# A change to a kernel

A Trainium2 kernel in raw Bass. Each change is traced through the code before it is run; then its result is given, and at the end why.

## The inputs

From the reference program:

~~~python
D_MODEL = 1024
BATCH = 1
SEQ = 512
DEPTH = 2
NSA_HEADS = 8
NSA_KV_GROUPS = 2
NSA_HPG = NSA_HEADS // NSA_KV_GROUPS
NSA_HEAD_DIM = 64
N_BRANCH = 3
CMP_BLOCK = 32
CMP_STRIDE = 16
CMP_HIDDEN = 256
SLC_BLOCK = 64
SLC_TOP_N = 16
WINDOW = 512
NSA_Q_BLOCK = 64
ROPE_THETA = 500000.0
ROPE_DIM = NSA_HEAD_DIM // 4
GDN_HEADS = 4
GDN_HEAD_DIM = 128
GDN_CONV = 4
GDN_CHUNK = 64
NSA_WIDTH = NSA_HEADS * NSA_HEAD_DIM
GDN_WIDTH = GDN_HEADS * GDN_HEAD_DIM
MIX_WIDTH = NSA_WIDTH + GDN_WIDTH
NSA_KV_WIDTH = N_BRANCH * 2 * NSA_KV_GROUPS * NSA_HEAD_DIM
NSA_GATE_WIDTH = NSA_HEADS * N_BRANCH
IN_SPLITS = (NSA_WIDTH, NSA_KV_WIDTH, NSA_GATE_WIDTH, 3 * GDN_WIDTH, GDN_HEADS, GDN_HEADS, GDN_WIDTH)
IN_WIDTH = sum(IN_SPLITS)
D_FF = 2816
FFN_CONV = 3
NORM_EPS = 1e-6
kernel_name = "hybrid_nsa_gdn_convffn_trunk"
_drawn_inputs = setup_inputs
def setup_inputs(seed: int = 0) -> dict:
    key = jax.random.key(seed)
    ks = jax.random.split(key, 24)
    f32 = jnp.float32
    def nrm(k, shape, scale):
        return scale * jax.random.normal(k, shape, f32)
    def gain(k, shape):
        return 1.0 + 0.02 * jax.random.normal(k, shape, f32)
    res = (2 * DEPTH) ** -0.5
    dt_init = jnp.exp(jax.random.uniform(ks[12], (DEPTH, GDN_HEADS), f32, math.log(1e-3), math.log(1e-1)))
    positions = (jax.random.randint(ks[1], (BATCH, 1), 0, 1024, jnp.int32)
                 + jnp.arange(SEQ, dtype=jnp.int32)[None, :])
    return {
        "x": nrm(ks[0], (BATCH, SEQ, D_MODEL), 1.0),
        "positions": positions,
        "attn_norm": gain(ks[2], (DEPTH, D_MODEL)),
        "w_in": nrm(ks[3], (DEPTH, D_MODEL, IN_WIDTH), D_MODEL ** -0.5),
        "nsa_q_norm": gain(ks[4], (DEPTH, NSA_HEAD_DIM)),
        "nsa_k_norm": gain(ks[5], (DEPTH, N_BRANCH, NSA_HEAD_DIM)),
        "cmp_pe": nrm(ks[6], (DEPTH, 2, CMP_BLOCK, NSA_HEAD_DIM), 0.1),
        "cmp_w1": nrm(ks[7], (DEPTH, 2, CMP_BLOCK * NSA_HEAD_DIM, CMP_HIDDEN), (CMP_BLOCK * NSA_HEAD_DIM) ** -0.5),
        "cmp_w2": nrm(ks[8], (DEPTH, 2, CMP_HIDDEN, NSA_HEAD_DIM), CMP_HIDDEN ** -0.5),
        "nsa_out_norm": gain(ks[9], (DEPTH, NSA_HEADS, NSA_HEAD_DIM)),
        "gdn_conv_w": nrm(ks[10], (DEPTH, GDN_CONV, 3 * GDN_WIDTH), GDN_CONV ** -0.5),
        "gdn_a_log": jnp.log(jax.random.uniform(ks[11], (DEPTH, GDN_HEADS), f32, 1.0, 16.0)),
        "gdn_dt_bias": dt_init + jnp.log(-jnp.expm1(-dt_init)),
        "gdn_out_norm": gain(ks[13], (DEPTH, GDN_HEAD_DIM)),
        "w_out": nrm(ks[14], (DEPTH, MIX_WIDTH, D_MODEL), res * MIX_WIDTH ** -0.5),
        "ffn_norm": gain(ks[15], (DEPTH, D_MODEL)),
        "w_up": nrm(ks[16], (DEPTH, D_MODEL, 2 * D_FF), D_MODEL ** -0.5),
        "ffn_conv_w": nrm(ks[17], (DEPTH, FFN_CONV, 2 * D_FF), FFN_CONV ** -0.5),
        "ffn_conv_b": nrm(ks[18], (DEPTH, 2 * D_FF), 0.01),
        "w_down": nrm(ks[19], (DEPTH, D_FF, D_MODEL), res * D_FF ** -0.5),
    }
def setup_inputs(seed=0):
    import zlib
    import numpy as np
    out = dict(_drawn_inputs(seed))
    spreads = {}
    factors = {'attn_norm': 3.416,
     'nsa_q_norm': 8.0,
     'nsa_k_norm': 8.0,
     'nsa_out_norm': 17.863,
     'gdn_out_norm': 8.0,
     'ffn_norm': 5.012,
     'ffn_conv_b': 8.0}
    for name, (base, spread) in spreads.items():
        noise = np.random.default_rng([zlib.crc32(name.encode()), seed]).standard_normal(out[name].shape)
        drawn = base * np.exp(spread * noise) if base else spread * noise
        out[name] = __import__('jax').numpy.asarray(drawn.astype(out[name].dtype))
    for name, factor in factors.items():
        out[name] = (out[name] * factor).astype(out[name].dtype)
    return out
~~~

## The kernel

This version passes the check below. Parts that the changes do not touch are left out, as marked.

~~~python
from contextlib import ExitStack
import concourse.bass as bass
from concourse import mybir
F32 = mybir.dt.float32
F32R = mybir.dt.float32r
BF16 = mybir.dt.bfloat16
I32 = mybir.dt.int32
ALU = mybir.AluOpType
ACT = mybir.ActivationFunctionType
AX = mybir.AxisListType
P = 128
D = 1024
T = 512
TT_ = T // P
KC = D // P
NH, DH, NG = 8, 64, 2
NQ = NH * DH
NKV = 3 * 2 * NG * DH
GH, GD, CH = 4, 128, 64
GW = GH * GD
BLK, STRIDE, HID = 32, 16, 256
FF = 2816
FK = FF // P
EPS = 1e-6
THETA, ROPE = 500000.0, 16
NEG = -1e30
PI = 3.1415925
C_Q, C_KV, C_G, C_QKV, C_AB, C_Z = 0, 512, 1280, 1304, 2840, 2848
PJ_W = NQ + NKV + NH * 3 + 2 * GH
PJ_G, PJ_A, PJ_B = 1280, 1304, 1308
PIECE = 2048
U_GQ, U_GK, U_GV, U_TAIL, U_KV, U_Q, U_Z, U_CK, U_CV, U_O0, U_UP, U_DN = 0, 1, 2, 3, 4, 5, 6, 7, 8, 9, 11, 22
N_UP, N_UNITS = 11, 28
N_PIECES = 2 * N_UNITS - 1
N_ITEMS = TT_ * 2 * NH
SIGNALS = dict(
    even_used=28, odd_used=27, hi_done=N_PIECES, split=N_PIECES, dense_done=3 * 20,
    squares=8, rstd=8, normed=8, params_free=1, hT_psum=24, h_hi=24, h_ready=24,
    proj_evac=28, gconv=12, gsilu=12, par_psum=1, par_ready=1,
    qk_squares=2, qk_rstd=2, q_ready=1, qkT_psum=6, qkT_ready=6, blkT_psum=2, blk_f32=2, blk_hi=2, blk_ready=2,
    hid_silu=2, hid_psum=1, hid_ready=1, cmp2_psum=1, stack_hi=1, q_stacked=1, k_stacked=1, kc_ss=1, kc_rstd=1, kc_ready=1, kcT_psum=1, kcT_ready=1, vc_ready=1,
    cs_psum=2, cs_shift=2, cs_exp=2, cp_ready=2, cpT_psum=2, cpT_ready=2, co_psum=4, o_init=4,
    s_psum=N_ITEMS, negmax=N_ITEMS, p_ready=N_ITEMS, pT_psum=N_ITEMS, pT_ready=N_ITEMS, pv_done=N_ITEMS, o_added=8,
    no_ss=TT_, no_rstd=TT_, o_final=1,
    ga_in=1, ga_exp=1, ga_out=1, gcum_psum=1, gcum_exp=1,
    raw_psum=12, raw_ev=4, rr_ready=4, vb_ready=4, decay_psum=4, dt_exp=4, forms=4, formsT_psum=16, formsT_ready=16,
    kk_psum=4, a_ready=4,
    lt_ready=12, y_psum=12, y_ready=10, xi_psum=8, xiT_psum=10, xi_ready=10, xiT_ready=12, uw_psum=4, uw_ready=4,
    s_ready=9, sg_ready=8, ws_psum=8, vn_ready=8, su_psum=8, oc_psum=8, og_ready=8, oss=4, orr=4, o_written=4,
    x_added=16, ffn_copied=44, ffn_conv=44, silu_ready=22, g_ready=22,
    g_hi_done=22, g_split=22, g_used=11, down_done=7,
)
LOOK_BACK = ("split", "even_used", "odd_used", "x_added", "ffn_conv", "params_free")
UNIT_STEPS = {U_KV: (1, 2, 4, 5, 6, 7), U_Q: (1, 2, 3, 4, 5, 6, 7), U_Z: (0, 1, 2, 3, 4, 5)}
def item_step(i):
    return i % 2 == 0 or i < 4
TILES = (0, 1, 2, 3)
def item(i):
    return TILES[i // (2 * NH)], i // NH % 2, i % NH
def pieces():
    return [(u, a) for u in range(N_UNITS) for a in range(2) if (u, a) != (N_UNITS - 1, 1)]
def loads_of(unit):
    return 2 if unit == U_TAIL or U_UP <= unit < U_DN else 1
def trunk(nc, depth, x, positions, attn_norm, w_in, nsa_q_norm, nsa_k_norm, cmp_pe, cmp_w1, cmp_w2, nsa_out_norm,
          gdn_conv_w, gdn_a_log, gdn_dt_bias, gdn_out_norm, w_out, ffn_norm, w_up, ffn_conv_w, ffn_conv_b, w_down, out):
    with ExitStack() as ctx:
        base = (nc.sbuf_base + 31) // 32 * 32
        top = [0]
        def at_word(name, shape, dt, word):
            return nc.alloc_sbuf_tensor_at(name, [P if shape[0] is None else shape[0]] + list(shape[1:]), dt,
                                           offset=base + 4 * word)
        def words(shape, dt=F32):
            n = 1
            for s in shape[1:]:
                n *= s
            return n if dt != BF16 else (n + 1) // 2
        def fixed(name, shape, dt=F32):
            t = at_word(name, shape, dt, top[0])
            top[0] += (words(shape, dt) + 7) // 8 * 8
            return t
        def zone(start, limit):
            pos = [start]
            def place(name, shape, dt=F32):
                t = at_word(name, shape, dt, pos[0])
                pos[0] += (words(shape, dt) + 7) // 8 * 8
                assert pos[0] <= limit, (name, pos[0], limit)
                return t
            return place
# ... lines 89 to 92 left out
        w_lo = fixed("w_lo", [P, 2, PIECE], F32R)
        q_stack = at_word("q_stack", [P, NH, T], F32R, W0)
        k_stack = at_word("k_stack", [P, 2, 2, NG, T], F32R, W0 + NH * T)
        xo = fixed("xo", [P, TT_, D])
        ident = fixed("ident", [P, P])
        ident_bf = fixed("ident_bf", [P, P], BF16)
# ... lines 99 to 102 left out
        after = fixed("after", [P, P])
# ... lines 104 to 126 left out
        END = (nc.sbuf_usable_end - base) // 4
# ... lines 128 to 149 left out
        A0 = Z1 - 4 * T
        c_prob = at_word("c_prob", [P, TT_, NH * 32], F32, A0)
        c_probT = at_word("c_probT", [P, TT_, 2 * P], F32, A0 + 1024)
        blk_hi = at_word("blk_hi", [P, 16, 64], F32R, A0)
# ... lines 154 to 169 left out
        aqkT = high("aqkT", [P, 2 * GH, CH])
        def of_tile(part, r):
            return qkvT[:, GH * part:GH * part + GH, r * P:(r + 1) * P]
        v_new, og, og_sq, state_g = (pj[:, i, 0:GW].rearrange("p (h d) -> p h d", h=GH) for i in range(4))
        state = pj[:, :, 512:512 + GD]
        def sm(lo, n, rows=P):
            return small[0:rows, lo:lo + n]
# ... lines 177 to 184 left out
        no_ss, no_rr = sm(544, 32), sm(576, 32)
# ... lines 186 to 188 left out
        inv_freq = sm(800, 8)
# ... lines 190 to 192 left out
        ps = [ctx.enter_context(nc.psum_tensor(f"bank{b}", [P, 512], F32)) for b in range(8)]
        sems = {n: ctx.enter_context(nc.semaphore(n)) for n in SIGNALS}
        const_ready = ctx.enter_context(nc.semaphore("const_ready"))
        rope_ready = ctx.enter_context(nc.semaphore("rope_ready"))
        rope_steps = ctx.enter_context(nc.semaphore("rope_steps"))
        x_loaded = ctx.enter_context(nc.semaphore("x_loaded"))
        pos_loaded = ctx.enter_context(nc.semaphore("pos_loaded"))
        par_loaded = ctx.enter_context(nc.semaphore("par_loaded"))
        bc_loaded = ctx.enter_context(nc.semaphore("bc_loaded"))
        raw_loaded = [ctx.enter_context(nc.semaphore(f"raw_loaded{i}")) for i in range(2)]
        pool_steps, sp_steps, pe_steps = (ctx.enter_context(nc.semaphore(n)) for n in ("pool_steps", "sp_steps", "pe_steps"))
        out_stored = ctx.enter_context(nc.semaphore("out_stored"))
        def sig(l, name, k):
            return sems[name], l * SIGNALS[name] + k + (SIGNALS[name] if name in LOOK_BACK else 0)
        def task_done(l, unit, j):
            before = 0
            for u in range(unit):
                before += 0 if u in (U_CK, U_CV) else 3
            if j == (0 if unit in (U_CK, U_CV) else 3):
                return sig(l, "odd_used", unit + 1)
            return sig(l, "dense_done", before + j + 1)
        loads_layer = [sum(loads_of(u) for u, a in pieces() if a == s) for s in range(2)]
        def piece_loaded(l, p):
            u, a = pieces()[p]
            n = sum(loads_of(v) for v, b in pieces() if b == a and v <= u)
            return raw_loaded[a], (l * loads_layer[a] + n) * 16
        def slot_free(l, p):
            u, a = pieces()[p]
            return sig(l, "odd_used" if a else "even_used", u)
        def kt_used(l, k):
            if k % 2 == 0:
                return sig(l, "g_used", k // 2 + 1)
            p = 2 * U_DN + k // 2
            return sig(l, "odd_used" if p % 2 else "even_used", p // 2 + 1)
        def over(ap, axis, n):
            a = ap.unsqueeze(axis)
            shape = list(a.shape)
            shape[axis] = n
            return a.broadcast_to(shape)
        def turned_bank(which, kc):
            return ps[kc if which == 0 else (kc + 4) % 8]
        def h4(ap):
            return ap.rearrange("p (h n) -> p h n", h=GH)
# ... lines 236 to 241 left out
        bc_q, bc_k = par_bc[:, 0:64], par_bc[:, 64:256].rearrange("p (b d) -> p b d", b=3)
        bc_no, bc_go = par_bc[:, 256:768], par_bc[:, 768:896]
        bc_al, bc_dt = par_bc[:, 896:900], par_bc[:, 900:904]
        block = ctx.enter_context(nc.Block())
        @block.sync
        def _(sp):
# ... lines 248 to 251 left out
            with sp.Fori(0, depth) as l:
                def load(p):
# ... lines 254 to 260 left out
                    if u in (U_GQ, U_GK, U_GV, U_KV, U_Q, U_Z):
                        col = {U_GQ: C_QKV, U_GK: C_QKV + GW, U_GV: C_QKV + 2 * GW, U_KV: C_KV, U_Q: C_Q, U_Z: C_Z}[u]
                        src = w_in[l].rearrange("(k p) n -> p k n", p=P)
                        parts = [(dst.rearrange("p (k n) -> p k n", k=4), src[:, 4 * a:4 * a + 4, col:col + 512])]
                    elif u == U_TAIL:
                        d = dst[:, 0:4 * 288].rearrange("p (k n) -> p k n", k=4)
                        src = w_in[l].rearrange("(k p) n -> p k n", p=P)[:, 4 * a:4 * a + 4, :]
                        parts = [(d[:, :, 0:280], src[:, :, 1024:1304]), (d[:, :, 280:288], src[:, :, C_AB:C_AB + 8])]
                    elif u in (U_CK, U_CV):
                        src = cmp_w1[l, u - U_CK].rearrange("(m p) n -> p m n", p=P)
                        parts = [(dst.rearrange("p (m n) -> p m n", m=8), src[:, 8 * a:8 * a + 8, :])]
                    elif u < U_UP:
                        c = (u - U_O0) * 512
                        src = w_out[l].rearrange("(k p) n -> p k n", p=P)
                        parts = [(dst.rearrange("p (k n) -> p k n", k=4), src[:, 4 * a:4 * a + 4, c:c + 512])]
                    elif u < U_DN:
                        c = (u - U_UP) * 256
                        src = w_up[l].rearrange("(k p) n -> p k n", p=P)[:, 4 * a:4 * a + 4, :]
# ... lines 279 to 294 left out
                        (2, 0, 44, ffn_conv_w[l, 2].rearrange("(r c) -> r c", c=P)),
                        (2, 44, 32, cmp_pe[l].rearrange("v (m s) d -> (v m) (s d)", s=2))]
                for b, r0, n, src in rows:
                    sp.dma_start(par_rows[r0:r0 + n, b, :], src).then_inc(par_loaded, 16)
                vecs = [(0, 64, nsa_q_norm[l]), (64, 192, nsa_k_norm[l].rearrange("b d -> (b d)")),
                        (256, 512, nsa_out_norm[l].rearrange("h d -> (h d)")), (768, 128, gdn_out_norm[l]),
                        (896, 4, gdn_a_log[l]), (900, 4, gdn_dt_bias[l])]
                for c, n, src in vecs:
                    sp.dma_start(par_bc[:, c:c + n], src.partition_broadcast(P)).then_inc(bc_loaded, 16)
                sp.dma_start(cmp_w2_sb[:, :, :, :], cmp_w2[l].rearrange("v (s p) d -> p v s d", p=P)).then_inc(bc_loaded, 16)
                for p in range(N_PIECES):
                    load(p)
            for t in range(TT_):
                sp.wait_ge(*sig(depth - 1, "x_added", 8 + 2 * t + 2))
                sp.dma_start(out[0, t * P:(t + 1) * P, :], x_res[:, t, :]).then_inc(out_stored, 16)
            sp.wait_ge(out_stored, 16 * TT_)
        N_PAR, N_BC = 7 * 16, 7 * 16
        @block.gpsimd
        def _(pool):
            for name in LOOK_BACK:
                pool.sem_inc(sems[name], SIGNALS[name])
            for t, v in ((ident, 0.0), (ident64, 0.0), (upto, 1.0), (sum_upto, 0.0), (after, 0.0), (chunk_rows, 0.0),
                         (level_mask, 0.0), (cmp_add, 0.0), (cmp_mul, 1.0), (minus_half, -0.5), (causal_bf, 0.0)):
                pool.memset(t[:], v)
            for i in range(ROPE // 2):
                pool.memset(inv_freq[:, i:i + 1], THETA ** (-2.0 * i / ROPE))
            pool.drain()
            pool.affine_select(out=ident[:, :], in_=ident[:, :], compare_op=ALU.not_equal, fill=1.0, base=0,
                               pattern=[[-1, P]], channel_multiplier=1)
            pool.affine_select(out=causal_bf[:, :], in_=causal_bf[:, :], compare_op=ALU.is_ge, fill=NEG, base=0,
                               pattern=[[-1, P]], channel_multiplier=1)
            for m, v in ((cmp_add, NEG), (cmp_mul, 0.0)):
                pool.affine_select(out=m[:, :, :], in_=m[:, :, :], compare_op=ALU.is_ge, fill=v, base=-(BLK - 1),
                                   pattern=[[P, TT_], [-STRIDE, 32]], channel_multiplier=1)
            for c in range(2):
                r = slice(CH * c, CH * c + CH)
                pool.drain()
                pool.affine_select(out=ident64[r, :], in_=ident64[r, :], compare_op=ALU.not_equal, fill=1.0, base=0,
                                   pattern=[[-1, CH]], channel_multiplier=1)
                pool.affine_select(out=upto[r, :], in_=upto[r, :], compare_op=ALU.is_ge, fill=0.0, base=0,
                                   pattern=[[1, CH]], channel_multiplier=-1)
                pool.memset(sum_upto[r, r], 1.0)
                pool.memset(after[r, r], 1.0)
                pool.memset(chunk_rows[r, c, :], 1.0)
                for k in range(6):
                    s = 1 << k
                    upper = level_mask[r, k, :].rearrange("p (b u s) -> p b u s", u=2, s=s)[:, :, 1, :]
# ... lines 342 to 363 left out
            pool.tensor_copy(ident_bf[:, :], ident[:, :])
            pool.drain().then_inc(const_ready, 1)
            def inverse_root(dst, src, n, rows, scale, done):
                pool.sem_inc(pool_steps, 1)
                pool.tensor_scalar(src, src, scale, EPS, ALU.mult, ALU.add)
                pool.drain()
                pool.tensor_tensor(dst, src, minus_half[0:rows, 0:n], ALU.pow).then_inc(sems[done], 1)
            with pool.Fori(0, depth) as l:
                def row_roots(which):
                    for t in range(TT_):
                        pool.wait_ge(*sig(l, "squares", 4 * which + t + 1))
                        inverse_root(rstd[:, t:t + 1], ssum[:, t:t + 1], 1, P, 1.0 / D, "rstd")
                row_roots(0)
                def deltanet():
                    def output_root(r):
                        pool.wait_ge(*sig(l, "oss", r + 1))
                        inverse_root(o_rr, o_ss, 4, P, 1.0 / GD, "orr")
                    for b in range(2):
# ... lines 382 to 390 left out
                        for n in range(4 * b, 4 * b + 4):
                            r, c = n // 2, n % 2
                            pool.wait_ge(*sig(l, "s_ready", n + 1))
                            whole = ex[:, 32 + 16 * c + 4 * r:32 + 16 * c + 4 * r + 4]
                            if n == 0:
# ... lines 396 to 412 left out
                for segment in range(1, 7):
# ... lines 414 to 416 left out
                    next(steps)
                for part in range(3):
                    next(steps, None)
                    if part == 0:
                        pool.wait_ge(*sig(l, "stack_hi", 1))
                        pool.sem_inc(pool_steps, 1)
# ... lines 423 to 429 left out
                for i in range(N_ITEMS):
                    if i >= 16 and i % 16 == 3:
                        pool.wait_ge(*sig(l, "no_ss", i // 16))
                        t = item(i - 16)[0]
                        inverse_root(no_rr[:, 8 * t:8 * t + 8], no_ss[:, 8 * t:8 * t + 8], 8, P, 1.0 / DH, "no_rstd")
                    if item_step(i):
                        next(steps, None)
                pool.wait_ge(*sig(l, "no_ss", TT_))
                last = slice(8 * TILES[-1], 8 * TILES[-1] + 8)
                inverse_root(no_rr[:, last], no_ss[:, last], 8, P, 1.0 / DH, "no_rstd")
                row_roots(1)
        @block.scalar
        def _(act):
# ... lines 443 to 446 left out
            with act.Fori(0, depth) as l:
                def split_hi(p):
                    if p >= N_PIECES:
                        return
                    act.wait_ge(*piece_loaded(l, p))
                    act.wait_ge(*slot_free(l, p))
                    n = 4 * 288 if p // 2 == U_TAIL else PIECE
                    act.activation(w_hi[:, p % 2, 0:n], raw[:, p % 2, 0:n], ACT.Copy).then_inc(sems["hi_done"], 1)
                def row_squares(t):
                    act.activation(xo[:, t, :], x_res[:, t, :], ACT.Square, accum_out=ssum[:, t:t + 1])
                    act.drain().then_inc(sems["squares"], 1)
                def h_round(which, gain):
                    for kc in range(KC):
                        act.wait_ge(*sig(l, "hT_psum", 8 * which + kc + 1))
                        bank = turned_bank(which, kc)
                        if gain is None:
                            act.activation(h_hi[:, kc, :], bank[:, :], ACT.Copy).then_inc(sems["h_hi"], 1)
                        else:
                            act.activation(h_hi[:, kc, :], bank[:, :], ACT.Copy,
                                           scale=gain[:, kc:kc + 1]).then_inc(sems["h_hi"], 1)
                act.wait_ge(x_loaded, 16 * TT_)
                for t in range(TT_):
# ... lines 469 to 513 left out
                def deltanet():
                    for b in range(2):
# ... lines 516 to 553 left out
                        for n in range(4 * b, 4 * b + 4):
# ... lines 555 to 557 left out
                            if c == 0 and r > 0:
                                act.wait_ge(*sig(l, "o_written", r))
                            src = h4(ps[6 + c][CH * (1 - c):CH * (1 - c) + CH, :])
                            act.activation(og[CH * c:CH * c + CH, :, :], src, ACT.Copy)
                            act.activation(og_sq[CH * c:CH * c + CH, :, :], src, ACT.Square)
                            act.drain().then_inc(sems["og_ready"], 1)
                            yield
                    yield
# ... lines 566 to 579 left out
                def keep_turned(i):
                    act.wait_ge(*sig(l, "qkT_psum", i + 1))
                    dst = qT[:, i, :] if i < 4 else kT[:, i - 4, :]
                    act.activation(dst, ps[i % 5][:, :], ACT.Copy).then_inc(sems["qkT_ready"], 1)
# ... lines 584 to 626 left out
                def exponentials(i):
                    n = (item(i)[0] + 1) * P
                    act.wait_ge(*sig(l, "negmax", i + 1))
                    if i >= 2:
                        act.wait_ge(*sig(l, "pT_psum", i - 1))
                    act.activation(prob[:, i % 2, 0:n], ps[i % 2][:, 0:n], ACT.Exp, bias=neg_max[:, i:i + 1],
                                   accum_out=row_sum[:, i:i + 1])
                    act.drain().then_inc(sems["p_ready"], 1)
                exponentials(0)
                for i in range(N_ITEMS):
# ... lines 637 to 655 left out
                def hidden_hi(k):
                    if k >= 2:
                        act.wait_ge(*kt_used(l, k - 2))
                    act.activation(g_hi[:, k % 2, :], g_mlp[:, k, :], ACT.Copy).then_inc(sems["g_hi_done"], 1)
# ... lines 660 to 683 left out
        def _(dve):
            def tt(o, a, b, op):
                return dve.tensor_tensor(o, a, b, op)
            dve.wait_ge(const_ready, 1)
            dve.wait_ge(pos_loaded, 16)
            dve.tensor_copy(pos_f, pos_i[:, :])
# ... lines 690 to 721 left out
            with dve.Fori(0, depth) as l:
                def split_lo(p):
                    if p >= N_PIECES:
                        return
                    n = 4 * 288 if p // 2 == U_TAIL else PIECE
                    dve.wait_ge(*sig(l, "hi_done", p + 1))
                    tt(w_lo[:, p % 2, 0:n], raw[:, p % 2, 0:n], w_hi[:, p % 2, 0:n], ALU.subtract).then_inc(sems["split"], 1)
                def normalize(which, t):
                    dve.wait_ge(*sig(l, "rstd", 4 * which + t + 1))
                    dve.tensor_scalar(xo[:, t, :], x_res[:, t, :], rstd[:, t:t + 1], None,
                                      ALU.mult).then_inc(sems["normed"], 1)
                def h_rest(which, gain):
                    for kc in range(KC):
                        dve.wait_ge(*sig(l, "h_hi", 8 * which + kc + 1))
                        bank = turned_bank(which, kc)
                        if gain is None:
                            tt(h_lo[:, kc, :], bank[:, :], h_hi[:, kc, :], ALU.subtract).then_inc(sems["h_ready"], 1)
                        else:
                            dve.scalar_tensor_tensor(out=h_lo[:, kc, :], in0=bank[:, :], scalar=gain[:, kc:kc + 1],
                                                     in1=h_hi[:, kc, :], op0=ALU.mult,
                                                     op1=ALU.subtract).then_inc(sems["h_ready"], 1)
# ... lines 743 to 788 left out
                def deltanet():
                    lanes = 2 * GH
                    def level(k):
                        tt(ltT[k % 2][:, :, :], akkT[:, :, :], over(level_mask[:, k, :], 1, lanes),
                           ALU.mult).then_inc(sems["lt_ready"], 1)
                    def lanes_of(bank):
                        return ps[bank][:, :].rearrange("p (k n) -> p k n", k=lanes)
                    def output_squares(r):
                        dve.wait_ge(*sig(l, "og_ready", 2 * r + 2))
                        dve.tensor_reduce(o_ss, og_sq, AX.X, ALU.add).then_inc(sems["oss"], 1)
                    def finish_tile(r):
                        dve.wait_ge(*sig(l, "orr", r + 1))
                        tt(og, og, over(o_rr, 2, GD), ALU.mult)
                        dve.drain()
                        tt(og, og, over(bc_go, 1, GH), ALU.mult)
                        dve.drain()
                        z = h4(xo[:, r, 512:1024])
                        tt(z, og, z, ALU.mult).then_inc(sems["o_written"], 1)
                    for b in range(2):
                        for r in (2 * b, 2 * b + 1):
# ... lines 809 to 869 left out
                        if b == 0:
                            dve.memset(state, 0.0).then_inc(sems["s_ready"], 1)
                        yield
                        yield
                        for n in range(4 * b, 4 * b + 4):
# ... lines 875 to 883 left out
                            dve.wait_ge(*sig(l, "sg_ready", n + 1))
                            tt(state, state_g, h4(ps[5][:, :]), ALU.add).then_inc(sems["s_ready"], 1)
                            if n % 4 == 2:
                                finish_tile(r - 1)
# ... lines 888 to 893 left out
                def heads(ap, n):
                    return ap.rearrange("p (h d) -> p h d", h=n)
                def q_of(t, n=2):
                    return pj[:, t:t + n, 0:512].rearrange("p t (h d) -> p t h d", h=NH)
                def k_of(b, t, n=2):
                    return pj[:, t:t + n, 512 + 256 * b:640 + 256 * b].rearrange("p t (g d) -> p t g d", g=NG)
                def over2(ap):
                    return lambda n: over(over(ap, 1, n), 1, 2)
# ... lines 902 to 945 left out
                for u in (U_KV, U_Q, U_Z):
                    for j in range(8):
                        if j == 3:
                            split_lo(2 * u + 2)
                        if j in UNIT_STEPS[u]:
                            next(steps)
# ... lines 952 to 955 left out
                    if u < U_Z:
                        split_lo(2 * u + 3)
                for _ in norms:
                    pass
                split_lo(2 * U_Z + 3)
                def blocks(kv):
                    dve.wait_ge(*sig(l, "blkT_psum", kv + 1))
# ... lines 963 to 981 left out
                blocks(1)
                split_lo(2 * U_CV)
                split_lo(2 * U_CV + 1)
                next(steps, None)
                next(steps, None)
# ... lines 987 to 1008 left out
                next(steps, None)
                c_all = c_prob[:, :, :].rearrange("p t (h n) -> p t h n", h=NH)
                for i in range(2):
                    cp, tiles = c_all[:, 2 * i:2 * i + 2, :, :], slice(2 * i, 2 * i + 2)
                    cm = c_max[:, 16 * i:16 * i + 16].rearrange("p (t h) -> p t h", t=2)
                    dve.wait_ge(*sig(l, "cs_psum", i + 1))
                    tt(cp, ps[i][:, :].rearrange("p (t h n) -> p t h n", t=2, h=NH), over(cmp_add[:, tiles, :], 2, NH), ALU.add)
                    dve.drain()
                    dve.tensor_reduce(cm, cp, AX.X, ALU.max)
                    dve.drain()
                    tt(cp, cp, over(cm, 3, 32), ALU.subtract).then_inc(sems["cs_shift"], 1)
                for i in range(2):
                    cp, tiles = c_all[:, 2 * i:2 * i + 2, :, :], slice(2 * i, 2 * i + 2)
                    dve.wait_ge(*sig(l, "cs_exp", i + 1))
                    tt(cp, cp, over(cmp_mul[:, tiles, :], 2, NH), ALU.mult).then_inc(sems["cp_ready"], 1)
                next(steps, None)
                dve.wait_ge(*sig(l, "stack_hi", 1))
                for g in range(NG):
                    rows, other = slice(DH * g, DH * g + DH), slice(DH * (1 - g), DH * (1 - g) + DH)
                    tt(q_stack[other, 4 * g:4 * g + 4, :], qT[rows, :, :], q_stack[rows, 4 * g:4 * g + 4, :], ALU.subtract)
                dve.drain().then_inc(sems["q_stacked"], 1)
                dve.drain()
                dve.tensor_reduce(c_sum.rearrange("p (t h) -> p t h", t=TT_), c_all, AX.X, ALU.add)
                dve.drain()
                dve.tensor_scalar(c_sum, c_sum, 1e-30, None, ALU.max)
                dve.drain()
                dve.reciprocal(c_coef, c_sum)
                dve.drain()
                for t in range(TT_):
                    cc = c_coef[:, 8 * t:8 * t + 8].rearrange("p (n g) -> p n g", g=NG)
                    tt(cc, cc, gate4[:, t, :, 0].rearrange("p (g n) -> p n g", g=NG), ALU.mult)
                dve.drain()
                next(steps, None)
                for t in range(TT_):
                    cc = c_coef[:, 8 * t:8 * t + 8].rearrange("p (n g) -> p n g", g=NG)
                    dve.wait_ge(*sig(l, "co_psum", t + 1))
                    tt(xo[:, t, 0:512].rearrange("p (g n d) -> p n g d", g=NG, d=DH),
                       ps[(4, 0, 1, 2)[t]][:, :].rearrange("p (n g d) -> p n g d", g=NG, d=DH), over(cc, 3, DH),
                       ALU.mult).then_inc(sems["o_init"], 1)
                next(steps, None)
                def add_branch(k):
                    t, b, _ = item(NH * k)
                    dve.reciprocal(coef, row_sum[:, 8 * k:8 * k + 8])
                    dve.drain()
                    tt(coef, coef, gate4[:, t, :, 1 + b], ALU.mult)
                    dve.drain()
                    dve.wait_ge(*sig(l, "pv_done", 8 * k + 8))
                    tt(heads(o_tmp[:, k % 2, :], NH), heads(ps[4][:, :], NH), over(coef, 2, DH),
                       ALU.mult).then_inc(sems["o_added"], 1)
                    dve.drain()
                    tt(xo[:, t, 0:512], xo[:, t, 0:512], o_tmp[:, k % 2, :], ALU.add)
                def norm_squares(t):
                    dve.drain()
                    tt(o_tmp[:, t % 2, :], xo[:, t, 0:512], xo[:, t, 0:512], ALU.mult)
                    dve.drain()
                    dve.tensor_reduce(no_ss[:, 8 * t:8 * t + 8], heads(o_tmp[:, t % 2, :], NH), AX.X,
                                      ALU.add).then_inc(sems["no_ss"], 1)
                    dve.drain()
                def norm_scale(t):
                    dve.wait_ge(*sig(l, "no_rstd", TILES.index(t) + 1))
                    o = heads(xo[:, t, 0:512], NH)
                    tt(o, o, over(no_rr[:, 8 * t:8 * t + 8], 2, DH), ALU.mult)
                    dve.drain()
                    tt(xo[:, t, 0:512], xo[:, t, 0:512], bc_no, ALU.mult)
                def row_max(i):
                    n = (item(i)[0] + 1) * P
                    dve.wait_ge(*sig(l, "s_psum", i + 1))
                    dve.tensor_reduce(neg_max[:, i:i + 1], ps[i % 2][:, 0:n], AX.X, ALU.max,
                                      negate=True).then_inc(sems["negmax"], 1)
                row_max(0)
                row_max(1)
                for i in range(N_ITEMS):
                    if item_step(i):
                        next(steps, None)
                    if i + 2 < N_ITEMS:
                        row_max(i + 2)
                    if i >= 8 and i % 8 == 0:
                        add_branch(i // 8 - 1)
                    if i >= 16 and i % 16 == 3:
                        norm_squares(item(i - 16)[0])
                    if i >= 16 and i % 16 == 5:
                        norm_scale(item(i - 16)[0])
                split_lo(2 * U_O0)
                split_lo(2 * U_O0 + 1)
                add_branch(7)
                norm_squares(TILES[-1])
                norm_scale(TILES[-1])
                dve.drain().then_inc(sems["o_final"], 1)
                dve.drain()
                dve.memset(conv_in[:, :, 0:4], 0.0)
                h_rest(1, None)
                for u in (U_O0, U_O0 + 1):
                    split_lo(2 * u + 2)
                    if u == U_O0:
                        split_lo(2 * u + 3)
                    c = (u - U_O0) * 512
                    for j in range(4):
                        dve.wait_ge(*task_done(l, u, j))
                        xs = x_res[:, j, c:c + 512]
                        tt(xs, xs, ps[4 * (u % 2) + j][:, :], ALU.add).then_inc(sems["x_added"], 1)
                        if u == U_O0 + 1 and j >= 1:
                            normalize(1, j - 1)
                normalize(1, 3)
                dve.sem_inc(sems["params_free"], 1)
                split_lo(2 * U_UP + 1)
                h_rest(2, gain_ffn)
                def hidden_lo(k):
                    dve.wait_ge(*sig(l, "g_hi_done", k + 1))
                    tt(g_lo[:, k % 2, :], g_mlp[:, k, :], g_hi[:, k % 2, :], ALU.subtract).then_inc(sems["g_split"], 1)
                for i in range(N_UP):
                    u = U_UP + i
                    split_lo(2 * u + 2)
                    if i == N_UP - 1:
                        hidden_lo(0)
                        hidden_lo(1)
                    for j in range(4):
# ... lines 1125 to 1133 left out
                        dve.drain().then_inc(sems["ffn_conv"], 1)
                    split_lo(2 * u + 3)
                    for j in range(2):
                        dve.wait_ge(*sig(l, "silu_ready", 2 * i + j + 1))
                        tt(g_mlp[:, 2 * i + j, :], conv_out[:, j, :], conv_out[:, 2 + j, :],
                           ALU.mult).then_inc(sems["g_ready"], 1)
                    dve.drain()
                for k in range(2, FK):
                    hidden_lo(k)
                    if k % 2 == 0 and k > 0:
                        split_lo(2 * U_DN + k // 2 + 1)
                for i in range(8):
                    if i < 7:
                        dve.wait_ge(*sig(l, "down_done", i + 1))
                    else:
                        dve.wait_ge(*sig(l, "even_used", N_UNITS))
                    xs = x_res[:, i // 2, (i % 2) * 512:(i % 2) * 512 + 512]
                    tt(xs, xs, ps[i][:, :], ALU.add).then_inc(sems["x_added"], 1)
        @block.tensor
        def _(pe):
            def three(o, a, b, start, stop):
                pe.matmul(o, a[0], b[0], start=start, stop=False)
                pe.matmul(o, a[0], b[1], start=False, stop=False)
                return pe.matmul(o, a[1], b[0], start=False, stop=stop)
            pe.wait_ge(const_ready, 1)
            with pe.Fori(0, depth) as l:
                def turn_rows(which, ready, bank_free):
                    for t in range(TT_):
                        ready(t)
                        for kc in range(KC):
                            if t == 0:
                                bank_free(kc)
                            last = pe.transpose(turned_bank(which, kc)[:, t * P:(t + 1) * P],
                                                xo[:, t, kc * P:(kc + 1) * P], ident[:, :])
                            if t == TT_ - 1:
                                last.then_inc(sems["hT_psum"], 1)
                def dense(u, which, bank_free, after_task=lambda j: None):
                    up = U_UP <= u < U_DN
                    channels = u <= U_GV or up
                    width = 288 if u == U_TAIL else 512
                    for a in range(2):
                        pe.wait_ge(*sig(l, "split", 2 * u + a + 1))
                        hi = w_hi[:, a, 0:4 * width].rearrange("p (k n) -> p k n", k=4)
                        lo = w_lo[:, a, 0:4 * width].rearrange("p (k n) -> p k n", k=4)
                        for j in range(4):
                            if a == 0:
                                bank_free(j)
                            bank = ps[j if u <= U_Z else 4 * (u % 2) + j]
                            for k in range(4):
                                kc = 4 * a + k
                                if j == 0:
                                    pe.wait_ge(*sig(l, "h_ready", 8 * which + kc + 1))
                                h = (h_hi[:, kc, :], h_lo[:, kc, :])
                                st, sp_ = kc == 0, kc == KC - 1
                                if channels:
                                    w = (hi[:, k, P * j:P * j + P], lo[:, k, P * j:P * j + P])
                                    last = three(bank[:, :], w, h, st, sp_)
                                else:
                                    h = (h[0][:, P * j:P * j + P], h[1][:, P * j:P * j + P])
                                    last = three(bank[:, 0:width], h, (hi[:, k, :], lo[:, k, :]), st, sp_)
                            if j == 3:
                                last.then_inc(sems["odd_used" if a else "even_used"], 1)
                            elif a == 1:
                                last.then_inc(sems["dense_done"], 1)
                            after_task(4 * a + j)
                def wait(name, k):
                    pe.wait_ge(*sig(l, name, k))
# ... lines 1201 to 1204 left out
                last.then_inc(sems["par_psum"], 1)
                turn_rows(0, lambda t: wait("normed", t + 1),
                          lambda kc: wait("par_ready", 1) if kc == 0 else wait("x_added", kc + 1 - 8))
                def decay_sums():
                    wait("ga_out", 1)
                    for i, m in enumerate((sum_upto[:, :], after[:, :], chunk_rows[:, 0, :], chunk_rows[:, 1, :])):
                        last = pe.matmul(ps[4][:, 16 * i:16 * i + 16], m, gdec, start=True, stop=True)
                    last.then_inc(sems["gcum_psum"], 1)
                def deltanet():
                    def lanes_mm(bank, lhs, rhs):
                        pe.sem_inc(pe_steps, 1)
                        for k in range(2 * GH):
                            for c in range(2):
                                rows = slice(CH * c, CH * c + CH)
                                r_ = rhs[rows, k, :] if rhs is not None else ident64[rows, :]
                                last = pe.matmul(ps[bank][rows, CH * k:CH * k + CH], lhs[rows, k, :], r_,
                                                 start=True, stop=True)
                        return last
                    wait("gsilu", 12)
                    for b in range(2):
                        for r in (2 * b, 2 * b + 1):
                            rb = r % 2
                            if r == 2:
                                wait("og_ready", 4)
                                wait("s_ready", 5)
                            elif rb == 1:
                                wait("formsT_ready", 4 * r)
                                wait("a_ready", r)
# ... lines 1233 to 1301 left out
                        for n in range(4 * b, 4 * b + 4):
# ... lines 1303 to 1306 left out
                            wait("uw_ready", 2 * b + 2)
                            wait("s_ready", n + 1)
                            if n % 4 >= 2:
                                wait("og_ready", n - 1)
                            for h in range(GH):
                                last = pe.matmul(bank[:, P * h:P * h + P], wq[:, rb, h, P * c:P * c + P], state[:, h, :],
# ... lines 1313 to 1328 left out
                def task_step(u, j):
                    if u == U_KV and j == 2:
                        decay_sums()
                    if j in UNIT_STEPS.get(u, ()):
                        next(steps)
                for u in range(U_Z + 1):
                    dense(u, 0, lambda j: wait("proj_evac", 4 * (u - 1) + j + 1) if u else wait("h_ready", j + 1),
                          lambda j: task_step(u, j))
                wait("proj_evac", 28)
                wait("q_ready", 1)
# ... lines 1339 to 1390 left out
                for t in range(TT_):
                    if t == 0:
                        wait("hid_ready", 1)
                    for n in range(NH // NG):
                        col = 256 * (t % 2) + 64 * n
                        last = pe.matmul(ps[t // 2][:, col:col + 64], qT[:, n, t * P:(t + 1) * P],
# ... lines 1397 to 1402 left out
                    for t in (2 * i, 2 * i + 1):
                        for g in range(NG):
                            col = 256 * (t % 2) + P * g
                            last = pe.transpose(ps[2 + i][:, col:col + P], c_prob[:, t, P * g:P * g + P], ident[:, :])
                    last.then_inc(sems["cpT_psum"], 1)
                next(steps, None)
                for t in range(TT_):
                    wait("cpT_ready", t // 2 + 1)
                    for g in range(NG):
                        last = pe.matmul(ps[(4, 0, 1, 2)[t]][:, 256 * g:256 * g + 256], c_probT[:, t, P * g:P * g + P],
                                         vc_diag[:, :], start=True, stop=True)
                    last.then_inc(sems["co_psum"], 1)
                next(steps, None)
                def scores(i):
                    t, b, h = item(i)
                    if i >= 2:
                        wait("p_ready", i - 1)
                    else:
                        wait("o_init", 2 + i)
                    n = (t + 1) * P
                    for part in range(2):
                        pe.matmul(ps[i % 2][:, 0:n], q_stack[:, h, t * P:(t + 1) * P], k_stack[:, part, b, h // 4, 0:n],
                                  start=part == 0, stop=False)
                    pe.matmul(ps[i % 2][:, t * P:n], ident_bf[:, :], causal_bf[:, :],
                              start=False, stop=True).then_inc(sems["s_psum"], 1)
                def turn(i):
                    t = item(i)[0]
                    wait("p_ready", i + 1)
                    if i >= 2:
                        wait("pT_ready", i - 1)
                    elif i == 0:
                        wait("o_init", 4)
                    for j in range(t + 1):
                        last = pe.transpose(ps[2 + i % 2][:, j * P:(j + 1) * P], prob[:, i % 2, j * P:(j + 1) * P], ident[:, :])
                    last.then_inc(sems["pT_psum"], 1)
                def weigh(i):
                    t, b, h = item(i)
                    k = i // 8
                    wait("pT_ready", i + 1)
                    if i > 0 and i % 8 == 0:
                        wait("o_added", k)
                    col = 512 + 256 * (b + 1) + 128 + DH * (h // 4)
                    for j in range(t + 1):
                        last = pe.matmul(ps[4][:, DH * h:DH * h + DH], probT[:, i % 2, j * P:(j + 1) * P],
                                         pj[:, j, col:col + DH], start=j == 0, stop=j == t)
                    last.then_inc(sems["pv_done"], 1)
                wait("q_stacked", 1)
                wait("k_stacked", 1)
                scores(0)
                scores(1)
                for i in range(N_ITEMS):
                    turn(i)
                    if item_step(i):
                        next(steps, None)
                    if i + 2 < N_ITEMS:
                        scores(i + 2)
                    if i >= 1:
                        weigh(i - 1)
                weigh(N_ITEMS - 1)
                wait("o_written", 4)
                wait("o_final", 1)
                turn_rows(1, lambda t: None, lambda kc: None)
                for u in (U_O0, U_O0 + 1):
                    dense(u, 1, (lambda j: wait("h_ready", 8 + j + 1)) if u == U_O0 else (lambda j: None))
                turn_rows(2, lambda t: wait("normed", 4 + t + 1), lambda kc: wait("x_added", kc + 1))
                for i in range(N_UP):
                    u = U_UP + i
                    dense(u, 2, (lambda j: wait("ffn_copied", 4 * (i - 2) + j + 1)) if i >= 2 else
                          (lambda j: wait("h_ready", 16 + j + 1)) if i == 0 else (lambda j: None))
                for k in range(FK):
                    p = 2 * U_DN + k // 2
                    a = p % 2
                    if k % 2 == 0:
                        wait("split", p + 1)
                    wait("g_split", k + 1)
                    cols = slice((k % 2) * 1024, (k % 2) * 1024 + 1024)
                    hi, lo = w_hi[:, a, cols], w_lo[:, a, cols]
                    for i in range(8):
                        if k == 0:
                            wait("ffn_copied", 40 + max(0, i - 3))
                        j, c = i // 2, slice((i % 2) * 512, (i % 2) * 512 + 512)
                        g = (g_hi[:, k % 2, P * j:P * j + P], g_lo[:, k % 2, P * j:P * j + P])
                        last = three(ps[i][:, :], g, (hi[:, c], lo[:, c]), k == 0, k == FK - 1)
# ... lines 1486 to 1488 left out
def kernel(**inputs):
# ... lines 1490 to 1497 left out
    aps = [nc.dram_tensor(f"in_{n}", arrays[n].shape, mybir.dt.from_np(arrays[n].dtype), kind="ExternalInput").ap()
           for n in names]
    out = nc.dram_tensor("out", arrays["x"].shape, F32, kind="ExternalOutput").ap()
# ... lines 1501 to 1504 left out
~~~

## The check

Each version is built for the chip and then run in the instruction-level simulator with its race detector on. The run must end, and the outputs must be finite and agree with the reference within bounds. A version can fail by a data race, a semaphore race, a deadlock, NaN or inf, wrong values, a read of memory that it has not written, or a refusal by the build. The simulator fills memory that was never written with NaN and refuses most reads of bytes that still belong to an earlier tile.

## Change 1, to the kernel above

~~~diff
--- before.py
+++ after.py
@@ -41,7 +41,7 @@
     hid_silu=2, hid_psum=1, hid_ready=1, cmp2_psum=1, stack_hi=1, q_stacked=1, k_stacked=1, kc_ss=1, kc_rstd=1, kc_ready=1, kcT_psum=1, kcT_ready=1, vc_ready=1,
     cs_psum=2, cs_shift=2, cs_exp=2, cp_ready=2, cpT_psum=2, cpT_ready=2, co_psum=4, o_init=4,
     s_psum=N_ITEMS, negmax=N_ITEMS, p_ready=N_ITEMS, pT_psum=N_ITEMS, pT_ready=N_ITEMS, pv_done=N_ITEMS, o_added=8,
-    no_ss=TT_, no_rstd=TT_, o_final=1,
+    no_ss=TT_, no_rstd=TT_, o_final=TT_,
     ga_in=1, ga_exp=1, ga_out=1, gcum_psum=1, gcum_exp=1,
     raw_psum=12, raw_ev=4, rr_ready=4, vb_ready=4, decay_psum=4, dt_exp=4, forms=4, formsT_psum=16, formsT_ready=16,
     kk_psum=4, a_ready=4,
@@ -313,11 +313,12 @@
         def _(pool):
             for name in LOOK_BACK:
                 pool.sem_inc(sems[name], SIGNALS[name])
+            for i in range(ROPE // 2):
+                pool.memset(inv_freq[:, i:i + 1], THETA ** (-2.0 * i / ROPE))
+            pool.drain().then_inc(const_ready, 1)
             for t, v in ((ident, 0.0), (ident64, 0.0), (upto, 1.0), (sum_upto, 0.0), (after, 0.0), (chunk_rows, 0.0),
                          (level_mask, 0.0), (cmp_add, 0.0), (cmp_mul, 1.0), (minus_half, -0.5), (causal_bf, 0.0)):
                 pool.memset(t[:], v)
-            for i in range(ROPE // 2):
-                pool.memset(inv_freq[:, i:i + 1], THETA ** (-2.0 * i / ROPE))
             pool.drain()
             pool.affine_select(out=ident[:, :], in_=ident[:, :], compare_op=ALU.not_equal, fill=1.0, base=0,
                                pattern=[[-1, P]], channel_multiplier=1)
@@ -1069,7 +1070,7 @@
                     o = heads(xo[:, t, 0:512], NH)
                     tt(o, o, over(no_rr[:, 8 * t:8 * t + 8], 2, DH), ALU.mult)
                     dve.drain()
-                    tt(xo[:, t, 0:512], xo[:, t, 0:512], bc_no, ALU.mult)
+                    tt(xo[:, t, 0:512], xo[:, t, 0:512], bc_no, ALU.mult).then_inc(sems["o_final"], 1)
                 def row_max(i):
                     n = (item(i)[0] + 1) * P
                     dve.wait_ge(*sig(l, "s_psum", i + 1))
@@ -1088,12 +1089,11 @@
                         norm_squares(item(i - 16)[0])
                     if i >= 16 and i % 16 == 5:
                         norm_scale(item(i - 16)[0])
-                split_lo(2 * U_O0)
-                split_lo(2 * U_O0 + 1)
                 add_branch(7)
                 norm_squares(TILES[-1])
+                split_lo(2 * U_O0)
                 norm_scale(TILES[-1])
-                dve.drain().then_inc(sems["o_final"], 1)
+                split_lo(2 * U_O0 + 1)
                 dve.drain()
                 dve.memset(conv_in[:, :, 0:4], 0.0)
                 h_rest(1, None)
@@ -1155,7 +1155,7 @@
                 pe.matmul(o, a[0], b[0], start=start, stop=False)
                 pe.matmul(o, a[0], b[1], start=False, stop=False)
                 return pe.matmul(o, a[1], b[0], start=False, stop=stop)
-            pe.wait_ge(const_ready, 1)
+            pe.wait_ge(const_ready, 2)
             with pe.Fori(0, depth) as l:
                 def turn_rows(which, ready, bank_free):
                     for t in range(TT_):
@@ -1421,7 +1421,7 @@
                         wait("o_init", 2 + i)
                     n = (t + 1) * P
                     for part in range(2):
-                        pe.matmul(ps[i % 2][:, 0:n], q_stack[:, h, t * P:(t + 1) * P], k_stack[:, part, b, h // 4, 0:n],
+                        pe.matmul(ps[i % 2][:, :], q_stack[:, h, t * P:(t + 1) * P], k_stack[:, part, b, h // 4, :],
                                   start=part == 0, stop=False)
                     pe.matmul(ps[i % 2][:, t * P:n], ident_bf[:, :], causal_bf[:, :],
                               start=False, stop=True).then_inc(sems["s_psum"], 1)
@@ -1459,9 +1459,16 @@
                     if i >= 1:
                         weigh(i - 1)
                 weigh(N_ITEMS - 1)
-                wait("o_written", 4)
-                wait("o_final", 1)
-                turn_rows(1, lambda t: None, lambda kc: None)
+                def mixed(t):
+                    wait("o_written", t + 1)
+                    wait("o_final", TILES.index(t) + 1)
+                def mixer_bank_free(kc):
+                    if kc == 0:
+                        wait("o_added", NH)
+                    elif kc < 4:
+                        wait("og_ready", 8)
+                        wait("s_ready", 9)
+                turn_rows(1, mixed, mixer_bank_free)
                 for u in (U_O0, U_O0 + 1):
                     dense(u, 1, (lambda j: wait("h_ready", 8 + j + 1)) if u == U_O0 else (lambda j: None))
                 turn_rows(2, lambda t: wait("normed", 4 + t + 1), lambda kc: wait("x_added", kc + 1))
~~~

### Trace

1. The hunks in order.
- H1: `o_final` goes from 1 to `TT_` = 4 increments per layer.
- H2: Pool moves the `inv_freq` memsets first and adds `pool.drain().then_inc(const_ready, 1)`; `const_ready` now ends at 2.
- H3: the last multiply of `norm_scale` on `xo[:, t, 0:512]` increments `o_final`.
- H4: `split_lo(2 * U_O0)` and `split_lo(2 * U_O0 + 1)` (p = 18, 19; `w_lo`, `raw`, `w_hi`, `hi_done`, `split`) move after `add_branch(7)`; the drain carrying `o_final` is removed.
- H5: PE waits for `const_ready` 2.
- H6: the two score matmuls write all 512 columns of `ps[i % 2]` and read all of `k_stack[:, part, b, h // 4, :]`.
- H7: PE's two waits before `turn_rows(1, ...)` become per-tile waits (`o_written`, `o_final`) and per-bank waits (`o_added`, `og_ready`, `s_ready`).

2. `const_ready` (H2, H5). Value 1 now means only `inv_freq`; value 2 means all constants. Both increments come from Pool drains in program order. PE waits for 2. DVE's line `dve.wait_ge(const_ready, 1)` is unchanged. Can DVE read a constant other than `inv_freq` before Pool has written it? The printed DVE reads are `level_mask`, `cmp_add` and `cmp_mul`, all inside the layer loop. The loop's normalisation begins with `normalize`, which waits on `rstd`. Pool increments `rstd` in `inverse_root`, after the second drain. `cmp_add` is also read after `cs_psum` from PE, and PE has waited for 2. These reads are ordered. `pos_f` does not depend on Pool's constants. Is DVE's wait for 1 met by different increments? The drain increment to 1 precedes the one to 2 on the same queue, so the first is the one that meets it. The rope lines 690 to 721 and ACT's opening lines 443 to 446 are left out.

3. `o_final` counts (H1, H3). `norm_scale` runs at i = 21, 37, 53 for tiles 0, 1, 2 (`i % 16 == 5`, `item(i - 16)[0]`) and once after the loop for tile 3. That is 4 increments, matching `TT_`. `sig` gives l·4 + t + 1: values 1 to 4 in layer 0, 5 to 8 in layer 1. The increment sits on the writing instruction, the last write of `xo[:, t, 0:512]`. Tile t's last `add_branch` is k = 2t + 1, at i = 16t + 16, before the squares at 16t + 19.

4. DVE reorder (H4). The new sequence is `add_branch(7)`, `norm_squares(3)`, `split_lo(18)`, `norm_scale(3)`, `split_lo(19)`, `dve.drain()`, memset, `h_rest(1, None)`. `norm_squares` opens with a drain after the add into `xo` and ends with one. `split_lo` writes `w_lo` after `hi_done` p + 1.
- `k_stack` and `q_stack` are placed by address at `W0`, 4096 + 4096 words, which is the size of `w_hi` plus `w_lo`. The definition of `W0` is left out. If they alias, is the overwrite ordered after the score matmuls? Both splits now come after `add_branch(7)`'s wait for `pv_done` 64, later than before, so the order only strengthens.
- Is there a cycle? `split_lo(19)` needs ACT's `split_hi(19)`, which needs `piece_loaded` and `odd_used` 9 from units already consumed. PE's transposes need `o_final` 4, which is issued before `split_lo(19)`. `norm_scale(3)` needs `no_rstd` 4 from Pool after `no_ss` 4, which is issued before `split_lo(18)`. DVE formerly waited for `hi_done` 19 and 20 before `add_branch(7)`; waiting later cannot add a cycle.
- The removed drain also ordered the final multiply before later DVE work. The kept `dve.drain()` after `split_lo(19)` covers that.

5. Wide scores (H6). The output is [128, 512] fp32, exactly one bank; the Trainium skill's "PSUM — Partial Sum Buffer" allows 512 columns per matmul. Part 0 has `start=True` and overwrites all columns, part 1 accumulates, and the mask matmul adds on `t * P:n`. `row_max` and `exponentials` still read `0:n`, so the extra columns are never used. `k_stack` columns 0:512 were already read at t = 3 (n = 512) under the single `k_stacked` wait, which precedes `scores(0)`; they are written before the first read.
- Is the wider write ordered against earlier readers of the bank? For i ≥ 2, `p_ready` i − 1 follows the Exp of item i − 2, which itself followed `negmax`.
- For i = 0, `o_init` 2 is tile 1's full read of `ps[0]`. For i = 1, `o_init` 3 is tile 2's full read of `ps[1]`. Both banks are free across all columns.
- Whether deltanet steps interleaved in the loop use columns of banks 0 or 1 lies in lines left out; the printed ones use banks 5, 6, 7.

6. Bank waits (H7). `turned_bank(1, kc)` is `ps[(kc + 4) % 8]`, and `bank_free` runs only at t = 0.
- kc = 0, bank 4: the last reader is `add_branch(7)`'s multiply, the eighth `o_added`; `NH` = 8 equals `o_added=8`. Closed.
- kc = 1, bank 5: read by `tt(state, state_g, h4(ps[5]...))`; the count is 1 memset plus 8 updates = 9, matching `s_ready=9`.
- kc = 2, 3, banks 6, 7: ACT reads `ps[6 + c]` and signals `og_ready` on a drain, 8 in all. Other readers in the chunk (the `vn_ready` step) are left out.
- kc = 4, 5, banks 0, 1: no wait here. The last scores, i = 62, 63, were read by Exp, and `turn(62)`, `turn(63)` waited on `p_ready` 63 and 64.
- kc = 6, 7, banks 2, 3: `weigh(62)` and `weigh(63)` waited on `pT_ready` 63 and 64, which mark the evacuation of those banks.

7. `xo` reads by the transposes. Tile t, kc 0 to 3, reads `xo[:, t, 0:512]` behind `o_final` t + 1. For kc 4 to 7 it reads `xo[:, t, 512:1024]` behind `o_written` t + 1, which `finish_tile(r)` increments on its write of `z`; the count is 4. While PE reads tiles 0 to 2, DVE writes only tile 3's columns: disjoint bytes. After bank 4 is released, `add_branch(7)` continues in SBUF only. `hT_psum` fires at t = 3, so ACT and DVE read each bank after its last transpose. The same skill page states that matmuls complete in program order. Later writes to `xo` by `row_squares` and `normalize` follow `x_added`, after the dense matmuls.

8. Weighing. The counts agree, no cycle appears, and each early PSUM write has a printed wait. The riskiest new access is PE's transpose into bank 4 while DVE is in `add_branch(7)`, closed by `wait("o_added", NH)`. The next risk is DVE running on `const_ready` 1, closed for the printed reads by the `rstd` wait. Residual risk sits in the unprinted rope and deltanet lines. The forecast is a pass.

Verdict before the run: it passes the check (chance of passing: 77 in 100).

### Result

The version read memory that it had not written, or went out of bounds.

~~~text
RuntimeError: Attempt to read data for sbuf tensor row_sum_99 (id: 56) accessed memory that's potentially conflicting with
  - h_lo_78 (line 70, 
~~~

## Trying a fix

The message says that a read of `row_sum` met bytes still held by `h_lo`; it is cut inside that entry. The printed reader is `add_branch`, whose `dve.reciprocal(coef, row_sum[:, 8 * k:8 * k + 8])` stands before its `pv_done` wait. For k = 0 to 6, `row_max(8k + 10)` precedes it: that score waited for `p_ready` 8k + 9, so all eight sums exist. For k = 7 the last is `row_max(63)`, whose score waited only for `p_ready` 62, leaving items 62 and 63 open. Before H4, the splits' `hi_done` waits came first and likely covered ACT's last exponentials. Step 4 called moving them harmless. The repair must order the reciprocal after those accumulator writes. A `p_ready` wait inside `add_branch` does so for every k and keeps the moved splits.

~~~diff
--- before.py
+++ after.py
@@ -1050,4 +1050,5 @@
                 def add_branch(k):
                     t, b, _ = item(NH * k)
+                    dve.wait_ge(*sig(l, "p_ready", 8 * k + 8))
                     dve.reciprocal(coef, row_sum[:, 8 * k:8 * k + 8])
                     dve.drain()
~~~

`p_ready` 8k + 8 comes from ACT's drain after the Exp that writes the eighth sum, so the read is ordered. No count changes, and later increments follow from the same ACT queue. No cycle arises: the existing `pv_done` 8k + 8 wait already needs that Exp. The remaining risk is another dependency that the moved `hi_done` waits carried, or a fault in the unprinted rope and deltanet lines that the early stop hid. A pass is likely. Chance of passing: 86 in 100.

The patched version passed the check.

The pass confirms that ordering the reciprocal after ACT's sums closes the reported read; the patched version was not run on a chip. The patch cures the fault. For k = 0 to 6 its wait repeats order that `row_max` already gave, and it gives up no part of the change. That the old `hi_done` waits covered the last exponentials remains a guess at left-out lines. The hunks passed together; none was tested alone.

## Why change 1 failed

The rule comes from the Trainium skill, "Trainium Architecture — The Big Picture": engines run in parallel and synchronise only through semaphores. DVE's program order therefore cannot show that ACT has written a sum. H4 moved the two `hi_done` waits behind `add_branch(7)`, and no printed wait ahead of its reciprocal then covers the sums of items 62 and 63.

A chip could scale heads 6 and 7 of tile 3, in the last branch added, by reciprocals of whatever those bytes held before, depending on timing (not run).

The trace in hindsight. Step 4 stood at the place and asked the wrong question: "DVE formerly waited for `hi_done` 19 and 20 before `add_branch(7)`; waiting later cannot add a cycle." It tested the moved waits for deadlock only and assumed that they ordered nothing but the splits. No step mentions `row_sum`.

Step 3's "at i = 16t + 16" holds for tiles 0 to 2 only; tile 3's call follows the loop. Step 8 named the wrong riskiest access: bank 4 is closed by `wait("o_added", NH)`, but the read of `row_sum` was open. Its "Residual risk sits in the unprinted rope and deltanet lines" was wrong too, since the open read is in printed lines and a wait there let the patched version pass.

To carry over. When a block containing a wait moves later in an engine's program, list every read and write that now runs ahead of it and find the semaphore wait, or chain of waits, that orders each against the conflicting access on another engine. Count the call after the loop separately, since look-ahead waits that cover the loop's trips stop short of the last items.
